# Starting credit of one on the semaphores that are waited on at layer offset zero, across all engines

A Trainium2 kernel in raw Bass, reviewed for correctness before it was run.

## The reference

~~~python
import jax, jax.numpy as jnp
from jax import lax
import numpy as np
D_MODEL = 2048
BATCH = 1
SEQ = 256
DEPTH = 2
D_MIX = D_MODEL
GROUP_W = D_MIX // 4
EPS = 1e-6
ROPE_THETA = 10000.0
RET_HEADS = 4
RET_HD = GROUP_W // RET_HEADS
RET_CHUNK = 128
GLA_HEADS = 4
GLA_DK = GROUP_W // 2 // GLA_HEADS
GLA_DV = GROUP_W // GLA_HEADS
GLA_GATE_RANK = 16
GLA_TAU = 16.0
GLA_CHUNK = 64
POOL_GROUPS = 4
POOL_GW = GROUP_W // POOL_GROUPS
POOL_WINDOWS = (2, 4, 8, 16)
MLA_HEADS = 4
MLA_NOPE = 128
MLA_ROPE = 64
MLA_V = GROUP_W // MLA_HEADS
MLA_Q_RANK = D_MODEL // 4
MLA_KV_RANK = D_MODEL // 8
MLA_QBLOCK = 128
SPLIT_SIZES = (
    GROUP_W, GROUP_W, GROUP_W, GROUP_W,
    GLA_HEADS * GLA_DK, GLA_HEADS * GLA_DK, GROUP_W, GROUP_W,
    GLA_GATE_RANK, GLA_GATE_RANK,
    GROUP_W, GROUP_W,
    MLA_Q_RANK, MLA_KV_RANK, MLA_ROPE, GROUP_W,
)
IN_COLS = sum(SPLIT_SIZES)
kernel_name = "bidir_hybrid_headgroup_block"
def _rmsnorm(x, g):
    xf = x.astype(jnp.float32)
    y = xf * lax.rsqrt(jnp.mean(xf * xf, axis=-1, keepdims=True) + EPS)
    return y * g.astype(jnp.float32)
def _rope_tables(dim, s):
    inv = 1.0 / (ROPE_THETA ** (jnp.arange(0, dim, 2, dtype=jnp.float32) / dim))
    ang = jnp.arange(s, dtype=jnp.float32)[:, None] * inv[None, :]
    return jnp.cos(ang), jnp.sin(ang)
def _rotate(x, cos, sin):
    half = x.shape[-1] // 2
    x1, x2 = x[..., :half], x[..., half:]
    return jnp.concatenate([x1 * cos - x2 * sin, x2 * cos + x1 * sin], axis=-1)
def _heads(t, h, d):
    b, s, _ = t.shape
    return t.reshape(b, s, h, d).transpose(0, 2, 1, 3)
def _head_rmsnorm(o, g):
    b, h, s, d = o.shape
    t = _rmsnorm(o.transpose(0, 2, 1, 3), g.reshape(h, d))
    return t.reshape(b, s, h * d)
def _retention_scan(q, k, v, gamma):
    b, h, s, dk = q.shape
    dv = v.shape[-1]
    c = RET_CHUNK
    n = s // c
    q = q.reshape(b, h, n, c, dk)
    k = k.reshape(b, h, n, c, dk)
    v = v.reshape(b, h, n, c, dv)
    log_g = jnp.log(gamma)
    idx = jnp.arange(c, dtype=jnp.float32)
    diff = idx[:, None] - idx[None, :]
    dmat = jnp.where(diff >= 0, jnp.exp(jnp.maximum(diff, 0.0)[None] * log_g[:, None, None]), 0.0)
    scores = jnp.einsum('bhnid,bhnjd->bhnij', q, k) * dmat[None, :, None]
    o_inner = jnp.einsum('bhnij,bhnje->bhnie', scores, v)
    k_dec = k * jnp.exp((c - 1 - idx)[None, :] * log_g[:, None])[None, :, None, :, None]
    kv = jnp.einsum('bhncd,bhnce->bhnde', k_dec, v)
    chunk_decay = jnp.exp(c * log_g)[:, None, None]
    def step(state, kv_n):
        return chunk_decay * state + kv_n, state
    _, s_before = lax.scan(step, jnp.zeros((b, h, dk, dv), jnp.float32), jnp.moveaxis(kv, 2, 0))
    s_before = jnp.moveaxis(s_before, 0, 2)
    q_dec = q * jnp.exp((idx + 1.0)[None, :] * log_g[:, None])[None, :, None, :, None]
    o_cross = jnp.einsum('bhncd,bhnde->bhnce', q_dec, s_before)
    return (o_inner + o_cross).reshape(b, h, s, dv)
def _gla_scan(q, k, v, log_a):
    b, h, s, dk = q.shape
    dv = v.shape[-1]
    c = GLA_CHUNK
    n = s // c
    q = q.reshape(b, h, n, c, dk)
    k = k.reshape(b, h, n, c, dk)
    v = v.reshape(b, h, n, c, dv)
    cum = jnp.cumsum(log_a.reshape(b, h, n, c, dk), axis=3)
    q_t = q * jnp.exp(cum)
    k_t = k * jnp.exp(-cum)
    mask = jnp.tril(jnp.ones((c, c), dtype=bool))
    scores = jnp.where(mask, jnp.einsum('bhnid,bhnjd->bhnij', q_t, k_t), 0.0)
    o_inner = jnp.einsum('bhnij,bhnje->bhnie', scores, v)
    last = cum[..., -1:, :]
    kv = jnp.einsum('bhncd,bhnce->bhnde', k * jnp.exp(last - cum), v)
    decay = jnp.exp(last[..., 0, :])
    def step(state, inp):
        kv_n, d_n = inp
        return d_n[..., None] * state + kv_n, state
    _, s_before = lax.scan(step, jnp.zeros((b, h, dk, dv), jnp.float32),
                           (jnp.moveaxis(kv, 2, 0), jnp.moveaxis(decay, 2, 0)))
    s_before = jnp.moveaxis(s_before, 0, 2)
    o_cross = jnp.einsum('bhncd,bhnde->bhnce', q_t, s_before)
    return (o_inner + o_cross).reshape(b, h, s, dv)
def _retention_branch(q, k, v, gate, norm_g, cos, sin):
    qh = _rotate(_heads(q, RET_HEADS, RET_HD), cos, sin)
    kh = _rotate(_heads(k, RET_HEADS, RET_HD), cos, sin) * (RET_HD ** -0.5)
    vh = _heads(v, RET_HEADS, RET_HD)
    gamma_f = 1.0 - 2.0 ** (-5.0 - jnp.arange(RET_HEADS, dtype=jnp.float32))
    gamma_b = gamma_f[::-1]
    o_f = _retention_scan(qh, kh, vh, gamma_f)
    o_b = jnp.flip(_retention_scan(jnp.flip(qh, 2), jnp.flip(kh, 2), jnp.flip(vh, 2), gamma_b), 2)
    return jax.nn.silu(gate) * _head_rmsnorm(o_f + o_b, norm_g)
def _gla_branch(q, k, v, gate, a_f, a_b, wa2_f, ba_f, wa2_b, ba_b, norm_g):
    qh = _heads(q, GLA_HEADS, GLA_DK) * (GLA_DK ** -0.5)
    kh = _heads(k, GLA_HEADS, GLA_DK)
    vh = _heads(v, GLA_HEADS, GLA_DV)
    la_f = _heads(jax.nn.log_sigmoid(a_f @ wa2_f + ba_f) / GLA_TAU, GLA_HEADS, GLA_DK)
    la_b = _heads(jax.nn.log_sigmoid(a_b @ wa2_b + ba_b) / GLA_TAU, GLA_HEADS, GLA_DK)
    o_f = _gla_scan(qh, kh, vh, la_f)
    o_b = jnp.flip(_gla_scan(jnp.flip(qh, 2), jnp.flip(kh, 2), jnp.flip(vh, 2), jnp.flip(la_b, 2)), 2)
    return jax.nn.silu(gate) * _head_rmsnorm(o_f + o_b, norm_g)
def _pool_branch(u, gate, pool_w, pool_scale):
    b, s, _ = u.shape
    ug = u.reshape(b, s, POOL_GROUPS, POOL_GW)
    cs = jnp.concatenate([jnp.zeros((b, 1, POOL_GROUPS, POOL_GW), jnp.float32),
                          jnp.cumsum(ug, axis=1)], axis=1)
    t = jnp.arange(s)
    outs = []
    for g, w_len in enumerate(POOL_WINDOWS):
        lo = jnp.clip(t - w_len // 2, 0, s)
        hi = jnp.clip(t + w_len // 2, 0, s)
        csg = cs[:, :, g]
        win_sum = jnp.take(csg, hi, axis=1) - jnp.take(csg, lo, axis=1)
        cnt = (hi - lo).astype(jnp.float32)[None, :, None]
        outs.append(win_sum / cnt - ug[:, :, g])
    pooled = jnp.stack(outs, axis=2)
    mixed = jnp.einsum('bsgc,gcd->bsgd', pooled, pool_w).reshape(b, s, GROUP_W)
    return jax.nn.silu(gate) * (mixed * pool_scale)
def _mla_branch(q_lat, kv_lat, k_pe, gate, q_norm_g, wq_b, kv_norm_g, wkv_b, qn_g, kn_g, cos, sin):
    b, s, _ = q_lat.shape
    q = (_rmsnorm(q_lat, q_norm_g) @ wq_b).reshape(b, s, MLA_HEADS, MLA_NOPE + MLA_ROPE)
    kv = (_rmsnorm(kv_lat, kv_norm_g) @ wkv_b).reshape(b, s, MLA_HEADS, MLA_NOPE + MLA_V)
    k_nope, v = kv[..., :MLA_NOPE], kv[..., MLA_NOPE:]
    k = jnp.concatenate([k_nope, jnp.broadcast_to(k_pe[:, :, None, :], (b, s, MLA_HEADS, MLA_ROPE))], axis=-1)
    q = _rmsnorm(q, qn_g)
    k = _rmsnorm(k, kn_g)
    c, sn = cos[:, None, :], sin[:, None, :]
    q = jnp.concatenate([q[..., :MLA_NOPE], _rotate(q[..., MLA_NOPE:], c, sn)], axis=-1)
    k = jnp.concatenate([k[..., :MLA_NOPE], _rotate(k[..., MLA_NOPE:], c, sn)], axis=-1)
    q = q.transpose(0, 2, 1, 3)
    k = k.transpose(0, 2, 1, 3)
    v = v.transpose(0, 2, 1, 3)
    scale = (MLA_NOPE + MLA_ROPE) ** -0.5
    nb = s // MLA_QBLOCK
    qb = q.reshape(b, MLA_HEADS, nb, MLA_QBLOCK, MLA_NOPE + MLA_ROPE).transpose(2, 0, 1, 3, 4)
    def attend(q_blk):
        sc = jnp.einsum('bhqd,bhkd->bhqk', q_blk, k).astype(jnp.float32) * scale
        p = jax.nn.softmax(sc, axis=-1)
        return jnp.einsum('bhqk,bhkd->bhqd', p, v)
    o = lax.map(attend, qb)
    o = o.transpose(1, 0, 3, 2, 4).reshape(b, s, MLA_HEADS * MLA_V)
    return jax.nn.silu(gate) * o
def setup_inputs(seed: int = 0) -> dict:
    key = jax.random.key(seed)
    ks = jax.random.split(key, 20)
    f32 = jnp.float32
    def nrm(k, shape, scale):
        return jax.random.normal(k, shape, f32) * scale
    def gain(k, shape):
        return 1.0 + 0.02 * jax.random.normal(k, shape, f32)
    return {
        "x": jax.random.normal(ks[0], (BATCH, SEQ, D_MODEL), f32),
        "norm_g": gain(ks[1], (DEPTH, D_MODEL)),
        "w_in": nrm(ks[2], (DEPTH, D_MODEL, IN_COLS), D_MODEL ** -0.5),
        "ret_norm_g": gain(ks[3], (DEPTH, GROUP_W)),
        "gla_wa2_f": nrm(ks[4], (DEPTH, GLA_GATE_RANK, GLA_HEADS * GLA_DK), GLA_GATE_RANK ** -0.5),
        "gla_ba_f": nrm(ks[5], (DEPTH, GLA_HEADS * GLA_DK), 0.1),
        "gla_wa2_b": nrm(ks[6], (DEPTH, GLA_GATE_RANK, GLA_HEADS * GLA_DK), GLA_GATE_RANK ** -0.5),
        "gla_ba_b": nrm(ks[7], (DEPTH, GLA_HEADS * GLA_DK), 0.1),
        "gla_norm_g": gain(ks[8], (DEPTH, GROUP_W)),
        "pool_w": nrm(ks[9], (DEPTH, POOL_GROUPS, POOL_GW, POOL_GW), POOL_GW ** -0.5),
        "pool_scale": gain(ks[10], (DEPTH, GROUP_W)),
        "mla_q_norm_g": gain(ks[11], (DEPTH, MLA_Q_RANK)),
        "mla_wq_b": nrm(ks[12], (DEPTH, MLA_Q_RANK, MLA_HEADS * (MLA_NOPE + MLA_ROPE)), MLA_Q_RANK ** -0.5),
        "mla_kv_norm_g": gain(ks[13], (DEPTH, MLA_KV_RANK)),
        "mla_wkv_b": nrm(ks[14], (DEPTH, MLA_KV_RANK, MLA_HEADS * (MLA_NOPE + MLA_V)), MLA_KV_RANK ** -0.5),
        "mla_qk_norm_q": gain(ks[15], (DEPTH, MLA_NOPE + MLA_ROPE)),
        "mla_qk_norm_k": gain(ks[16], (DEPTH, MLA_NOPE + MLA_ROPE)),
        "w_out": nrm(ks[17], (DEPTH, D_MIX, D_MODEL), D_MIX ** -0.5),
    }
def reference(x, norm_g, w_in, ret_norm_g, gla_wa2_f, gla_ba_f, gla_wa2_b, gla_ba_b, gla_norm_g,
              pool_w, pool_scale, mla_q_norm_g, mla_wq_b, mla_kv_norm_g, mla_wkv_b,
              mla_qk_norm_q, mla_qk_norm_k, w_out):
    s = x.shape[1]
    cos_r, sin_r = _rope_tables(RET_HD, s)
    cos_m, sin_m = _rope_tables(MLA_ROPE, s)
    points = [int(p) for p in np.cumsum(SPLIT_SIZES)[:-1]]
    for l in range(DEPTH):
        h = _rmsnorm(x, norm_g[l]).astype(x.dtype)
        z = (h @ w_in[l]).astype(jnp.float32)
        (rq, rk, rv, rg, gq, gk, gv, gg, ga_f, ga_b, pv, pg, mq, mkv, mkr, mg) = jnp.split(z, points, axis=-1)
        y_a = _retention_branch(rq, rk, rv, rg, ret_norm_g[l], cos_r, sin_r)
        y_b = _gla_branch(gq, gk, gv, gg, ga_f, ga_b, gla_wa2_f[l], gla_ba_f[l],
                          gla_wa2_b[l], gla_ba_b[l], gla_norm_g[l])
        y_c = _pool_branch(pv, pg, pool_w[l], pool_scale[l])
        y_d = _mla_branch(mq, mkv, mkr, mg, mla_q_norm_g[l], mla_wq_b[l], mla_kv_norm_g[l], mla_wkv_b[l],
                          mla_qk_norm_q[l], mla_qk_norm_k[l], cos_m, sin_m)
        y = jnp.concatenate([y_a, y_b, y_c, y_d], axis=-1).astype(x.dtype)
        x = x + y @ w_out[l]
    return x
_drawn_inputs = setup_inputs
def setup_inputs(seed=0):
    import zlib
    import numpy as np
    out = dict(_drawn_inputs(seed))
    spreads = {}
    factors = {'ret_norm_g': 7.433,
     'gla_ba_f': 4.872,
     'gla_ba_b': 4.912,
     'gla_norm_g': 7.328,
     'pool_scale': 8.0,
     'mla_q_norm_g': 8.0,
     'mla_kv_norm_g': 8.0,
     'mla_qk_norm_q': 8.0,
     'mla_qk_norm_k': 8.0}
    for name, (base, spread) in spreads.items():
        noise = np.random.default_rng([zlib.crc32(name.encode()), seed]).standard_normal(out[name].shape)
        drawn = base * np.exp(spread * noise) if base else spread * noise
        out[name] = __import__('jax').numpy.asarray(drawn.astype(out[name].dtype))
    for name, factor in factors.items():
        out[name] = (out[name] * factor).astype(out[name].dtype)
    return out
~~~

## The kernel before

This version passed the check below.

Parts that the change does not touch are left out, as marked.

~~~python
from contextlib import ExitStack
import concourse.bass as bass
from concourse import mybir
F32 = mybir.dt.float32
F32R = mybir.dt.float32r
I32 = mybir.dt.int32
ALU = mybir.AluOpType
ACT = mybir.ActivationFunctionType
AX_X = mybir.AxisListType.X
P = 128
D_MODEL, SEQ, DEPTH = 2048, 256, 2
MT = SEQ // P
KT = D_MODEL // P
GROUP_W = D_MODEL // 4
HEADS = 4
HD = GROUP_W // HEADS
GT = GROUP_W // P
EPS = 1e-6
GLA_DK, GLA_RANK, GLA_TAU, GLA_CHUNK = 64, 16, 16.0, 64
POOL_WINDOWS = (2, 4, 8, 16)
POOL_REACH = P + max(POOL_WINDOWS) // 2
NOPE, ROPE, Q_RANK, KV_RANK = 128, 64, 512, 256
QK_W = NOPE + ROPE
LAT_W = KV_RANK + 2 * GLA_RANK + ROPE
WA_ROW = 32
RING = 4
GRAN = 2 * 512
SLOT = {"D": 0, "C": GT, "B": 2 * GT, "A": 3 * GT}
STAGES = (
# ... lines 30 to 32 left out
    + [(n, 512, "x", 0, KT, 2) for n in ("pv", "pg", "gqk", "gv", "gg", "rq", "rk", "rv", "rg")]
    + [(f"out{i}", 512, "y", 0, KT, 2) for i in range(4)]
)
PLAN = []
END = {}
for s_, (n_, w_, t_, b_, k_, per_) in enumerate(STAGES):
    for q_ in range(k_ // per_):
        PLAN.append((s_, [b_ + per_ * q_ + i_ for i_ in range(per_)]))
    END[n_] = len(PLAN)
GRANULES = len(PLAN)
PER_RING = GRANULES // RING
assert GRANULES % RING == 0 and len(STAGES) % 2 == 0
STAGE_OF = {n_: s_ for s_, (n_, *_) in enumerate(STAGES)}
CONSTS, nc_ = {}, 0
for n_, w_ in (("ident", P), ("tri_f", P), ("tri_b", P), ("after", P), ("before", P),
               ("decay", HEADS * 3 * P), ("rcos", MT * HD // 2), ("rsin", MT * HD // 2),
               ("mcos", MT * ROPE // 2), ("msin", MT * ROPE // 2), ("mnsin", MT * ROPE // 2),
               ("band", 4 * MT * POOL_REACH)):
    CONSTS[n_] = (nc_, w_)
    nc_ += w_
CONST_W = nc_
G_NORM, G_Y, G_QN, G_KVN, G_QK = 0, KT, 2 * KT, 2 * KT + 4, 2 * KT + 6
GAIN_W = 2 * KT + 8
M_POOL, M_WA, M_ROPE = 0, GROUP_W, 2 * GROUP_W
MAT_W = 2 * GROUP_W + 2 * ROPE
class Signal:
    def __init__(self, sem, per_layer):
        self.sem, self.per_layer = sem, per_layer
    def at(self, l, n):
        return l * self.per_layer + n
def build(nc, x_in, stream, mats_in, gains_in, consts_in, out):
    with ExitStack() as ctx:
        def sb(name, shape, dt=F32):
            return ctx.enter_context(nc.sbuf_tensor(name, shape, dt))
        def signal(name, per_layer):
            return Signal(ctx.enter_context(nc.semaphore(name)), per_layer)
        raw = [sb(f"raw{r}", [P, GRAN]) for r in range(RING)]
        hi = [sb(f"hi{r}", [P, GRAN], F32R) for r in range(RING)]
        lo = [sb(f"lo{r}", [P, GRAN], F32R) for r in range(RING)]
        xT_hi = sb("xT_hi", [P, KT, SEQ], F32R)
        xT_lo = sb("xT_lo", [P, KT, SEQ], F32R)
        yT_hi = sb("yT_hi", [P, KT, SEQ], F32R)
        yT_lo = sb("yT_lo", [P, KT, SEQ], F32R)
        x = sb("x", [P, MT, D_MODEL])
        consts = sb("consts", [P, CONST_W])
        gains_all = sb("gains_all", [P, DEPTH * GAIN_W])
        gains = sb("gains", [P, GAIN_W])
        mats = sb("mats", [P, MAT_W])
        rope_tab = sb("rope_tab", [P, 2, 2, MT, ROPE])
        gate0 = sb("gate0", [P, MT, GROUP_W])
        gate1 = sb("gate1", [P, MT, GROUP_W])
        aT = sb("aT", [P, MT, P])
        q_heads = sb("q_heads", [P, 2, 2, 2, SEQ])
        k_dec = sb("k_dec", [P, 2, 2, 2 * P])
        keep_bits = sb("keep_bits", [P, 2, P], I32)
        work = sb("work", [P, 8448])
        stat = sb("stat", [P, 64])
        def const(name):
            at, w = CONSTS[name]
            return consts[:, at:at + w]
        def area(at, width, pattern=None, **sizes):
            v = work[:, at:at + width]
            return v.rearrange(pattern, **sizes) if pattern else v
        zq = area(0, 1024, "p (m c) -> p m c", m=MT)
        zlat = area(1024, MT * LAT_W, "p (m c) -> p m c", m=MT)
# ... lines 98 to 124 left out
        rot_a = area(3072, 1024, "p (n c) -> p n c", n=MT * HEADS)
        sq_a = area(3072, 512)
        kT_a = area(4096, 1024, "p (h t) -> p h t", h=HEADS)
        z_rk = area(5120, 1024, "p (m c) -> p m c", m=MT)
        v_a = area(6144, 1024, "p (m c) -> p m c", m=MT)
        cols, cols_d = iter(range(64)), iter(range(1728, 1792))
        def stats(n):
            at = [next(cols) for _ in range(n)][0]
            return stat[:, at:at + n]
        def stats_d(n):
            at = [next(cols_d) for _ in range(n)][0]
            return work[:, at:at + n]
        x_sq = stats(MT * 4).rearrange("p (m c) -> p m c", m=MT)
        x_ms, x_rs = stats(MT), stats(MT)
        lq_sq, lq_ms, lq_rs = stats(MT), stats(MT), stats(MT)
        lk_sq, lk_ms, lk_rs, kpe_sq = stats(MT), stats(MT), stats(MT), stats(MT)
        q_sq, q_rs, k_sq, k_rs = stats_d(8), stats_d(8), stats_d(8), stats_d(8)
        q_ms, k_ms = q_sq, k_sq
        top, neg_top, p_sum, p_inv = stats_d(8), stats_d(8), stats_d(8), stats_d(8)
        o_sq, o_ms, o_rs = stats(8), stats(8), stats(8)
        minus_half = stats(8)
        pair = [[ctx.enter_context(nc.psum_tensor(f"pair{a}{m}", [P, 512], F32)) for m in range(MT)]
                for a in range(2)]
        bank = [ctx.enter_context(nc.psum_tensor(f"bank{b}", [P, 512], F32)) for b in range(4)]
        loaded = [signal(f"loaded{r}", 16 * PER_RING) for r in range(RING)]
        rounded = [signal(f"rounded{r}", PER_RING) for r in range(RING)]
        split = [signal(f"split{r}", PER_RING) for r in range(RING)]
        multiplied = [signal(f"multiplied{r}", PER_RING) for r in range(RING)]
        taken = [signal(f"taken{a}", len(STAGES)) for a in range(2)]
        x_loaded = [signal(f"x_loaded{c}", 0) for c in range(4)]
        ident_loaded = signal("ident_loaded", 0)
        gains_loaded = signal("gains_loaded", 0)
        consts_loaded = signal("consts_loaded", 0)
        mats_loaded = signal("mats_loaded", 16)
        stored = signal("stored", 0)
        cleared = signal("cleared", 0)
        bits_ready = signal("bits_ready", 2)
        added = [signal(f"added{c}", MT) for c in range(4)]
        gains_ready = signal("gains_ready", 1)
        act_step = signal("act_step", 4)
        dve_step = signal("dve_step", 24)
        pool_step = signal("pool_step", 0)
        tabs_ready = signal("tabs_ready", 6)
        x_filled, xT_rounded, xT_ready = signal("x_filled", 8), signal("xT_rounded", KT), signal("xT_ready", KT)
        x_squared, x_ms_ready, x_rs_ready = signal("x_squared", 8), signal("x_ms_ready", 1), signal("x_rs_ready", 1)
        zq_ready, zlat_ready = signal("zq_ready", MT), signal("zlat_ready", MT)
        lq_squared, lq_ms_ready, lq_rs_ready = signal("lq_squared", MT), signal("lq_ms_ready", 1), signal("lq_rs_ready", 1)
        lk_squared, lk_ms_ready, lk_rs_ready = signal("lk_squared", 2 * MT), signal("lk_ms_ready", 1), signal("lk_rs_ready", 1)
        lq_filled, lqT_rounded, lqT_ready = signal("lq_filled", 2), signal("lqT_rounded", 4), signal("lqT_ready", 4)
        lk_filled, lkT_rounded, lkT_ready = signal("lk_filled", 1), signal("lkT_rounded", 2), signal("lkT_ready", 2)
        aT_filled, aT_ready = signal("aT_filled", 1), signal("aT_ready", 1)
        gate0_ready, gate1_ready = signal("gate0_ready", 2 * MT), signal("gate1_ready", 2 * MT)
        q_ready, kv_ready = signal("q_ready", 2 * MT), signal("kv_ready", 2 * MT)
        q_squared, q_ms_ready, q_rs_ready = signal("q_squared", MT), signal("q_ms_ready", 1), signal("q_rs_ready", 1)
        k_squared, k_ms_ready, k_rs_ready = signal("k_squared", MT), signal("k_ms_ready", 1), signal("k_rs_ready", 1)
        q_sq_read = signal("q_sq_read", 4)
        ob_sq_read, oa_sq_read = signal("ob_sq_read", 2), signal("oa_sq_read", 2)
        q_scaled, k_scaled = signal("q_scaled", 1), signal("k_scaled", 1)
        q_turned, k_turned = signal("q_turned", 1), signal("k_turned", 1)
        tq_filled, qT_rounded, qT_ready = signal("tq_filled", 2), signal("qT_rounded", 2), signal("qT_ready", 2)
        tk_filled, kT_rounded, kT_ready = signal("tk_filled", 2), signal("kT_rounded", 2), signal("kT_ready", 2)
        tr_filled, qr_ready, krT_ready = signal("tr_filled", 2), signal("qr_ready", 2), signal("krT_ready", 1)
        sd_filled, top_ready, probs_ready = signal("sd_filled", 4), signal("top_ready", 4), signal("probs_ready", 8)
        inv_ready = signal("inv_ready", 1)
        pt_filled, probsT_ready, pv_done = signal("pt_filled", 4), signal("probsT_ready", 4), signal("pv_done", 4)
        yD_ready, yD_filled = signal("yD_ready", 8), signal("yD_filled", 2)
        yTD_rounded, yTD_ready = signal("yTD_rounded", 4), signal("yTD_ready", 4)
        u_ready, cp_filled, pooled_ready = signal("u_ready", MT), signal("cp_filled", 2), signal("pooled_ready", 2)
        cm_filled, yC_ready, yC_filled = signal("cm_filled", 2), signal("yC_ready", 2), signal("yC_filled", 2)
        yTC_rounded, yTC_ready = signal("yTC_rounded", 4), signal("yTC_ready", 4)
        zb_ready, v_b_ready = signal("zb_ready", MT), signal("v_b_ready", MT)
        la_filled, soft_ready, la_ready = signal("la_filled", 2), signal("soft_ready", 2), signal("la_ready", 2)
        cum_filled, e_ready = signal("cum_filled", 2), signal("e_ready", 4)
        rem_filled, e_rem_ready = signal("rem_filled", 2), signal("e_rem_ready", 2)
        tb_filled, q_b_ready, k_b_ready = signal("tb_filled", 2), signal("q_b_ready", 4), signal("k_b_ready", 2)
        k_dec_ready = signal("k_dec_ready", 4)
        sb_filled, picked_ready, score_b_ready = signal("sb_filled", 4), signal("picked_ready", 4), signal("score_b_ready", 2)
        kv_filled, kv_kept, state_ready = signal("kv_filled", 6), signal("kv_kept", 12), signal("state_ready", 8)
        ob_filled, ob_squared, ob_ms_ready, ob_rs_ready = (
            signal("ob_filled", 2), signal("ob_squared", 2), signal("ob_ms_ready", 1), signal("ob_rs_ready", 1))
        yB_ready, yB_filled = signal("yB_ready", 8), signal("yB_filled", 2)
        yTB_rounded, yTB_ready = signal("yTB_rounded", 4), signal("yTB_ready", 4)
        z_rq_ready, z_rk_ready, v_a_ready = signal("z_rq_ready", MT), signal("z_rk_ready", MT), signal("v_a_ready", MT)
        rq_turned, rk_turned = signal("rq_turned", 2), signal("rk_turned", 2)
        aq_filled, qT_a_ready = signal("aq_filled", 2), signal("qT_a_ready", 2)
        ak_filled, kT_a_ready = signal("ak_filled", 2), signal("kT_a_ready", 2)
        sa_filled, score_a_ready = signal("sa_filled", 4), signal("score_a_ready", 4)
        oa_filled, oa_squared, oa_ms_ready, oa_rs_ready = (
            signal("oa_filled", 2), signal("oa_squared", 2), signal("oa_ms_ready", 1), signal("oa_rs_ready", 1))
        yA_ready, yA_filled = signal("yA_ready", 8), signal("yA_filled", 2)
        yTA_rounded, yTA_ready = signal("yTA_rounded", 4), signal("yTA_ready", 4)
        def bcast(ap, axis, n):
            shape = list(ap.shape)
            assert shape[axis] == 1
            shape[axis] = n
            return ap.broadcast_to(shape)
        def per_head(s):
            return s.rearrange("p (m h o) -> p m h o", m=MT, o=1)
        block = ctx.enter_context(nc.Block())
        @block.sync
        def _(sp):
            with sp.Fori(0, DEPTH) as l:
                sp.wait_ge(cm_filled.sem, cm_filled.at(l, 0))
                sp.wait_ge(la_ready.sem, la_ready.at(l, 0))
                sp.dma_start(mats[:], mats_in[l]).then_inc(mats_loaded.sem, 16)
                with sp.Fori(0, PER_RING) as k:
                    for r in range(RING):
                        sp.wait_ge(split[r].sem, l * PER_RING + k)
                        sp.dma_start(raw[r][:], stream[l, k, r]).then_inc(loaded[r].sem, 16)
            for c in range(4):
                sp.wait_ge(added[c].sem, DEPTH * MT)
                sp.dma_start(out.rearrange("(m p) (c n) -> c p m n", p=P, c=4)[c],
                             x[:, :, c * 512:(c + 1) * 512]).then_inc(stored.sem, 16)
            sp.wait_ge(stored.sem, 64)
        @block.tensor
        def _(pe):
            pe.wait_ge(ident_loaded.sem, 16)
            ident = const("ident")
            with pe.Fori(0, DEPTH) as l:
                pos = [0]
                def wait(sig, n):
                    pe.wait_ge(sig.sem, sig.at(l, n))
                def granules(upto):
                    for j in range(pos[0], upto):
                        s, slots = PLAN[j]
                        name, width, src, base, n_slots, per = STAGES[s]
                        a, r = s % 2, j % RING
                        first = slots[0] == base
                        if first:
                            wait(taken[a], MT * (s // 2))
                        if name == "mq":
                            wait(xT_ready, slots[-1] + 1)
                        if name == "wq0" and first:
                            wait(lqT_ready, 4)
                        if name == "wkv0" and first:
                            wait(lkT_ready, 2)
                        if name == "out0" and slots[0] % GT == 0:
                            wait((yTD_ready, yTC_ready, yTB_ready, yTA_ready)[slots[0] // GT], 4)
                        wait(split[r], j // RING + 1)
                        t_hi, t_lo = (xT_hi, xT_lo) if src == "x" else (yT_hi, yT_lo)
                        for i, slot in enumerate(slots):
                            w_hi = hi[r][:, i * 512:i * 512 + width]
                            w_lo = lo[r][:, i * 512:i * 512 + width]
                            for m in range(MT):
# ... lines 269 to 274 left out
                                mm = nc.tensor.matmul(acc, a_lo, w_hi, start=False, stop=last)
                        mm.then_inc(multiplied[r].sem, 1)
                    pos[0] = upto
                def turn(b, tiles):
                    for i, tile in enumerate(tiles):
                        t = nc.tensor.transpose(bank[b][:, i * P:(i + 1) * P], tile, ident)
                    return t
                def turn_x(f):
                    turn(f % 4, [x[:, m, kt * P:(kt + 1) * P] for kt in (2 * f, 2 * f + 1)
                                 for m in range(MT)]).then_inc(x_filled.sem, 1)
                for f in range(8):
                    if f == 0:
                        wait(yA_ready, 0)
                    if f == 2:
                        wait(yTA_ready, 0)
                    if f >= 4:
                        wait(xT_ready, 2 * (f - 4) + 2)
                    if f % 2 == 0:
                        pe.wait_ge(x_loaded[f // 2].sem, 16)
                        wait(added[f // 2], 0)
                    turn_x(f)
                    if f == 5:
# ... lines 297 to 397 left out
                wait(u_ready, MT)
                pe.wait_ge(consts_loaded.sem, 16)
                band = const("band").rearrange("p (g s t) -> p g s t", g=4, s=MT)
                for f in range(2):
# ... lines 402 to 413 left out
                for m in range(MT):
                    for g in range(4):
                        mm = nc.tensor.matmul(bank[2 + m][:, g * P:(g + 1) * P],
                                              pooledT[:, g, m * P:(m + 1) * P],
                                              mats[:, M_POOL + g * P:M_POOL + (g + 1) * P],
                                              start=True, stop=True)
                    mm.then_inc(cm_filled.sem, 1)
                granules(63)
                wait(yC_ready, 2)
                turn_y(0, gate1, yC_filled)
                wait(aT_ready, 1)
                for m in range(MT):
                    nc.tensor.matmul(bank[2 + m][:], aT[:, m, :], mats[:, M_WA:M_WA + GROUP_W],
                                     start=True, stop=True).then_inc(la_filled.sem, 1)
                granules(68)
                wait(la_ready, 2)
                wait(yTC_ready, 4)
                for d, tri in enumerate(("tri_f", "tri_b")):
# ... lines 432 to 449 left out
                def scores_b(m):
                    for d in range(2):
                        if m == 0:
                            wait(e_rem_ready, d + 1)
                        for f in range(2):
                            mm = nc.tensor.matmul(
                                bank[(2 + 2 * m + d) % 4][:, f * SEQ:(f + 1) * SEQ],
                                e_neg[:, d, f, m * P:(m + 1) * P],
                                q_heads[:, d, f, :, m * P:(m + 1) * P], start=True, stop=True)
                        mm.then_inc(sb_filled.sem, 1)
                wait(q_b_ready, 4)
                wait(k_b_ready, 2)
# ... lines 462 to 471 left out
                wait(k_dec_ready, 2)
                wait(picked_ready, 3)
                outer_kv(0, 2, 0, 0, 0)
                outer_kv(1, 3, 0, 1, 0)
                outer_kv(2, 0, 0, 1, 1)
                granules(78)
                wait(k_dec_ready, 4)
                wait(picked_ready, 4)
                outer_kv(3, 1, 1, 0, 0)
                wait(kv_kept, 4)
                outer_kv(4, 2, 1, 1, 1)
                outer_kv(5, 3, 1, 0, 1)
                granules(82)
                wait(score_b_ready, 2)
                wait(state_ready, 8)
                wait(kv_kept, 12)
# ... lines 488 to 531 left out
                                              start=True, stop=True)
                    mm.then_inc(sa_filled.sem, 1)
                granules(100)
                wait(v_a_ready, MT)
                wait(score_a_ready, 4)
                for m in range(MT):
                    for h in range(HEADS):
                        for j in range(MT):
                            mm = nc.tensor.matmul(bank[m][:, h * HD:(h + 1) * HD],
                                                  score_a[:, h, j, m * P:(m + 1) * P],
                                                  v_a[:, j, h * HD:(h + 1) * HD],
                                                  start=(h == 0 and j == 0), stop=(h == 3 and j == 1),
                                                  skip_group_check=True)
                    mm.then_inc(oa_filled.sem, 1)
                granules(109)
                wait(yA_ready, 8)
                turn_y(2, gate1, yA_filled)
                granules(GRANULES)
        @block.scalar
        def _(act):
            act.dma_start(const("ident"), consts_in[:, 0:P]).then_inc(ident_loaded.sem, 16)
            act.dma_start(gains_all[:], gains_in).then_inc(gains_loaded.sem, 16)
            for c in range(4):
                act.dma_start(x[:, :, c * 512:(c + 1) * 512],
                              x_in.rearrange("(m p) (c n) -> c p m n", p=P, c=4)[c]).then_inc(x_loaded[c].sem, 16)
            act.dma_start(consts[:, P:], consts_in[:, P:]).then_inc(consts_loaded.sem, 16)
            def square_x(c):
                for m in range(MT):
                    nc.scalar.activation(bank_free_scratch(m), x[:, m, c * 512:(c + 1) * 512], ACT.Square,
                                         accum_out=x_sq[:, m, c:c + 1]).then_inc(x_squared.sem, 1)
            def bank_free_scratch(m):
                return gate0[:, m, :]
            for c in range(3):
                act.wait_ge(x_loaded[c].sem, 16)
                if c > 0:
                    act.wait_ge(x_squared.sem, 2 * c)
                square_x(c)
            with act.Fori(0, DEPTH) as l:
                pos, step = [0], [0]
                def wait(sig, n):
                    act.wait_ge(sig.sem, sig.at(l, n))
                def splits(upto):
                    for j in range(pos[0], upto):
                        r = j % RING
                        wait(loaded[r], 16 * (j // RING + 1))
                        wait(multiplied[r], j // RING)
                        per, width = len(PLAN[j][1]), STAGES[PLAN[j][0]][1]
                        cut = [t[r][:].rearrange("p (i n) -> p i n", i=2)[:, 0:per, 0:width] for t in (hi, raw)]
                        nc.scalar.activation(cut[0], cut[1], ACT.Copy).then_inc(rounded[r].sem, 1)
                    pos[0] = upto
                def chained(ins):
                    step[0] += 1
                    ins.then_inc(act_step.sem, 1)
                    wait(act_step, step[0])
                def stage_done(name):
                    wait(multiplied[(END[name] - 1) % RING], (END[name] - 1) // RING + 1)
                def take(name, dst, rs, ready, func=ACT.Copy, cols=512):
                    stage_done(name)
# ... lines 590 to 594 left out
                    for m in range(MT):
                        act.sem_inc(taken[a].sem, 1)
                take_n = {"mq": 2, "lat": 2, "mg": 2, "wq0": 2, "wq1": 4, "wkv0": 2, "wkv1": 4, "pv": 2,
                          "pg": 2, "gqk": 2, "gv": 2, "gg": 4, "rq": 2, "rk": 2, "rv": 2, "rg": 4}
# ... lines 599 to 610 left out
                splits(6)
                wait(added[3], 0)
                act.wait_ge(x_loaded[3].sem, 16)
                wait(x_squared, 6)
                square_x(3)
# ... lines 616 to 634 left out
                if True:
                    act.wait_ge(cleared.sem, 5)
                nc.scalar.activation(aT[32:64, :, :], bank[3][32:64, 0:MT * P].rearrange("p (m t) -> p m t", m=MT),
                                     ACT.Copy).then_inc(aT_ready.sem, 1)
# ... lines 639 to 678 left out
                wait(tr_filled, 1)
                act.wait_ge(cleared.sem, 5)
                for i in range(2):
                    nc.scalar.activation(q_heads[64 * i:64 * i + 64, 0, :, i, :],
# ... lines 683 to 709 left out
                splits(65)
                round_tiles(0, yC_filled, yTC_rounded, yT_hi, 0, G_Y + SLOT["C"], slot0=SLOT["C"])
                for m in range(MT):
                    wait(la_filled, m + 1)
                    chained(nc.scalar.activation(la[:, m, :], bank[2 + m][:], ACT.Abs))
                for m in range(MT):
                    chained(nc.scalar.activation(la[:, m, :], la[:, m, :], ACT.Exp, scale=-1.0))
                for m in range(MT):
                    nc.scalar.activation(la[:, m, :], la[:, m, :], ACT.Ln, bias=1.0).then_inc(soft_ready.sem, 1)
                splits(66)
                take("gv", lambda m: v_b[:, m, :], x_rs, v_b_ready)
# ... lines 721 to 748 left out
                splits(82)
                wait(yC_filled, 2)
                take("rq", lambda m: gate1[:, m, :], x_rs, z_rq_ready)
                splits(84)
# ... lines 753 to 765 left out
                splits(96)
                for f in range(2):
                    wait(ak_filled, f + 1)
                    nc.scalar.activation(kT_a[:, 2 * f:2 * f + 2, :].rearrange("p h t -> p (h t)"), bank[2 + f][:],
                                         ACT.Copy).then_inc(kT_a_ready.sem, 1)
                splits(98)
                take("rv", lambda m: v_a[:, m, :], x_rs, v_a_ready)
                splits(102)
                for m in range(MT):
                    wait(oa_filled, m + 1)
                    if m:
                        wait(oa_sq_read, m)
                    nc.scalar.activation(sq_a, bank[m][:], ACT.Square).then_inc(oa_squared.sem, 1)
                splits(106)
                take("rg", lambda m: gate1[:, m, :], x_rs, gate1_ready, func=ACT.Silu)
                splits(111)
                round_tiles(0, yA_filled, yTA_rounded, yT_hi, 2, G_Y + SLOT["A"], slot0=SLOT["A"])
                for c in range(3):
                    splits(114 + 8 * c)
                    wait(added[c], MT)
                    act.wait_ge(x_squared.sem, x_squared.at(l, 8 + 2 * c))
                    square_x(c)
                splits(GRANULES)
                assert step[0] == act_step.per_layer, step[0]
        @block.vector
        def _(dve):
            with dve.Fori(0, DEPTH) as l:
                pos, step = [0], [0]
                def wait(sig, n):
                    dve.wait_ge(sig.sem, sig.at(l, n))
                def splits(upto):
                    for j in range(pos[0], upto):
                        r = j % RING
                        wait(rounded[r], j // RING + 1)
                        per, width = len(PLAN[j][1]), STAGES[PLAN[j][0]][1]
                        cut = [t[r][:].rearrange("p (i n) -> p i n", i=2)[:, 0:per, 0:width] for t in (lo, raw, hi)]
                        nc.vector.tensor_tensor(cut[0], cut[1], cut[2].bitcast(F32), ALU.subtract
                                                ).then_inc(split[r].sem, 1)
                    pos[0] = upto
                def chained(ins):
                    step[0] += 1
                    ins.then_inc(dve_step.sem, 1)
                    wait(dve_step, step[0])
                def lo_tiles(rounded_, ready, dst_hi, dst_lo, b0, gain, n_banks=2, slot0=0, r0=0):
                    for f in range(n_banks):
                        wait(rounded_, r0 + 2 * f + 2)
                        for i in range(2):
                            kt = 2 * f + i
                            nc.vector.scalar_tensor_tensor(
                                out=dst_lo[:, slot0 + kt, :], in0=bank[(b0 + f) % 4][:, i * SEQ:(i + 1) * SEQ],
                                scalar=gains[:, gain + kt:gain + kt + 1], in1=dst_hi[:, slot0 + kt, :].bitcast(F32),
                                op0=ALU.mult, op1=ALU.subtract).then_inc(ready.sem, 1)
                def mean_square(sq, ms, width, ready):
                    nc.vector.tensor_scalar(ms, sq, 1.0 / width, EPS, ALU.mult, ALU.add).then_inc(ready.sem, 1)
                dve.wait_ge(gains_loaded.sem, 16)
                wait(yTA_rounded, 0)
                nc.vector.tensor_copy(gains[:], gains_all[:, bass.ds(l * GAIN_W, GAIN_W)]).then_inc(gains_ready.sem, 1)
                splits(4)
# ... lines 824 to 834 left out
                lo_tiles(lqT_rounded, lqT_ready, yT_hi, yT_lo, 0, G_QN, slot0=SLOT["B"])
                dve.wait_ge(consts_loaded.sem, 16)
                wait(score_b_ready, 0)
                for d, tri in enumerate(("tri_f", "tri_b")):
                    nc.vector.tensor_scalar(keep_bits[:, d, :], const(tri), -1.0, None, ALU.mult
# ... lines 840 to 876 left out
                def table(which, part, n):
                    return bcast(rope_tab[:, which, part].rearrange("p m (o c) -> p m o c", o=1), 2, n)
                chained(nc.vector.tensor_tensor(qr[:], q_sb[:, :, :, NOPE:], table(0, 0, HEADS), ALU.mult))
                for a in range(2):
# ... lines 881 to 947 left out
                for m in range(MT):
                    wait(cm_filled, m + 1)
                    nc.vector.tensor_tensor(gate1[:, m, :], bank[2 + m][:], gate1[:, m, :], ALU.mult
                                            ).then_inc(yC_ready.sem, 1)
                splits(65)
                lo_tiles(yTC_rounded, yTC_ready, yT_hi, yT_lo, 0, G_Y + SLOT["C"], slot0=SLOT["C"])
                for m in range(MT):
                    wait(soft_ready, m + 1)
                    nc.vector.scalar_tensor_tensor(out=la[:, m, :], in0=bank[2 + m][:], scalar=0.0, in1=la[:, m, :],
                                                   op0=ALU.min, op1=ALU.subtract).then_inc(la_ready.sem, 1)
                splits(72)
                wait(tb_filled, 1)
# ... lines 960 to 978 left out
                wait(e_rem_ready, 2)
                dve.wait_ge(cleared.sem, 5)
                decay_k(0)
                wait(bits_ready, 2)
                def pick(m):
                    for d, dst in enumerate((score_b[:, m], picked)):
                        wait(sb_filled, 2 * m + d + 1)
                        if m == 1 and d == 1:
                            wait(score_b_ready, 1)
                        nc.vector.tensor_tensor(
                            dst.bitcast(I32), bank[(2 + 2 * m + d) % 4][:].rearrange("p (h i) -> p h i", h=HEADS).bitcast(I32),
                            bcast(keep_bits[:, d:d + 1, :], 1, HEADS), ALU.bitwise_and).then_inc(picked_ready.sem, 1)
                    wait(picked_ready, 2 * m + 2)
                    nc.vector.tensor_tensor(score_b[:, m], score_b[:, m], picked[:], ALU.add
                                            ).then_inc(score_b_ready.sem, 1)
                splits(76)
                pick(0)
# ... lines 996 to 1020 left out
                def turn_heads(z, z_ready, rot, turned):
# ... lines 1022 to 1025 left out
                    def tab(name, n):
                        return bcast(const(name).rearrange("p (m o c) -> p m o c", m=MT, o=1), 2, n)
                    chained(nc.vector.tensor_tensor(rr, zz, tab("rcos", 2 * HEADS), ALU.mult))
                    za = z[:].rearrange("p m (h a c) -> p m h a c", h=HEADS, a=2)
# ... lines 1030 to 1067 left out
                for m in range(MT):
                    gated(m, gate1, m, o_rs, yA_ready)
                splits(111)
                lo_tiles(yTA_rounded, yTA_ready, yT_hi, yT_lo, 2, G_Y + SLOT["A"], slot0=SLOT["A"])
                for c in range(4):
                    splits(min(114 + 8 * c, GRANULES))
                    j = END[f"out{c}"] - 1
                    wait(multiplied[j % RING], j // RING + 1)
                    for m in range(MT):
                        at = x[:, m, c * 512:(c + 1) * 512]
                        nc.vector.tensor_tensor(at, pair[STAGE_OF[f"out{c}"] % 2][m][:], at, ALU.add
                                                ).then_inc(added[c].sem, 1)
                    wait(added[c], MT)
                    for m in range(MT):
                        dve.sem_inc(taken[STAGE_OF[f"out{c}"] % 2].sem, 1)
                assert step[0] == dve_step.per_layer, step[0]
        @block.gpsimd
        def _(pool):
# ... lines 1086 to 1090 left out
            pool.memset(aT[64:65, :, :], 1.0).then_inc(cleared.sem, 1)
            with pool.Fori(0, DEPTH) as l:
                def wait(sig, n):
                    pool.wait_ge(sig.sem, sig.at(l, n))
                def rsqrt(ms, rs, ms_ready, rs_ready):
                    wait(ms_ready, 1)
# ... lines 1097 to 1120 left out
def shape_constants():
# ... lines 1122 to 1142 left out
    def angles(dim):
        inv = (1.0 / (np.float32(10000.0) ** (np.arange(0, dim, 2, dtype=np.float32) / np.float32(dim)))).astype(np.float32)
        a = (np.arange(SEQ, dtype=np.float32)[:, None] * inv[None, :]).astype(np.float64)
        return a.reshape(MT, P, dim // 2).transpose(1, 0, 2)
    put("rcos", np.cos(angles(HD)))
    put("rsin", np.sin(angles(HD)))
# ... lines 1149 to 1160 left out
    put("band", cut)
    return c.astype(np.float32)
def lay_out(a):
    import numpy as np
# ... lines 1165 to 1169 left out
    y_rows = [g * GROUP_W for g in (3, 2, 1, 0)]
    stream = np.zeros((DEPTH, GRANULES, P, 2, 512), np.float32)
    for l in range(DEPTH):
        j = 0
        for name, width, src, base, n_slots, per in STAGES:
            if name.startswith("out"):
                c = int(name[3:])
# ... lines 1177 to 1185 left out
            j += n_slots // per
    stream = stream.reshape(DEPTH, PER_RING, RING, P, GRAN)
    def columns(v):
        return v.reshape(-1, P).T
    gains = np.zeros((P, DEPTH, GAIN_W), np.float32)
    mats = np.zeros((DEPTH, P, MAT_W), np.float32)
    for l in range(DEPTH):
        gains[:, l] = np.concatenate([
            columns(a["norm_g"][l]), np.ones((P, GT), np.float32), columns(a["pool_scale"][l]),
# ... lines 1195 to 1204 left out
        mats[l, :, M_ROPE + ROPE:] = a["mla_qk_norm_k"][l][NOPE:]
    return {"x_in": a["x"].reshape(SEQ, D_MODEL), "stream": stream, "mats_in": mats,
            "gains_in": gains.reshape(P, DEPTH * GAIN_W), "consts_in": shape_constants()}
def kernel(**inputs):
    import numpy as np
# ... lines 1210 to 1214 left out
    args = [nc.dram_tensor(n, v.shape, F32, kind="ExternalInput").ap() for n, v in arrays.items()]
    out = nc.dram_tensor("out", (SEQ, D_MODEL), F32, kind="ExternalOutput").ap()
    build(nc, *args, out)
    result = run_bass_kernel_spmd(nc, [arrays], core_ids=[0])
    return result.results[0]["out"].reshape(1, SEQ, D_MODEL)
~~~

## The change

Several semaphores guard buffers reused from one layer to the next, and in layer 0 their waits were for the value zero. The change gives each of them a starting credit of one. The engine that owns the semaphore raises it before its layer loop, and `Signal.at` adds `primed` to every threshold. Each wait then has a real increment behind it from the first trip, with the dependencies between engines unchanged. Two sync-engine waits that computed their thresholds by hand are moved to `at`.

~~~diff
--- before.py
+++ after.py
@@ -55,18 +55,18 @@
 GAIN_W = 2 * KT + 8
 M_POOL, M_WA, M_ROPE = 0, GROUP_W, 2 * GROUP_W
 MAT_W = 2 * GROUP_W + 2 * ROPE
 class Signal:
-    def __init__(self, sem, per_layer):
-        self.sem, self.per_layer = sem, per_layer
+    def __init__(self, sem, per_layer, primed):
+        self.sem, self.per_layer, self.primed = sem, per_layer, primed
     def at(self, l, n):
-        return l * self.per_layer + n
+        return l * self.per_layer + (n + self.primed)
 def build(nc, x_in, stream, mats_in, gains_in, consts_in, out):
     with ExitStack() as ctx:
         def sb(name, shape, dt=F32):
             return ctx.enter_context(nc.sbuf_tensor(name, shape, dt))
-        def signal(name, per_layer):
-            return Signal(ctx.enter_context(nc.semaphore(name)), per_layer)
+        def signal(name, per_layer, primed=0):
+            return Signal(ctx.enter_context(nc.semaphore(name)), per_layer, primed)
         raw = [sb(f"raw{r}", [P, GRAN]) for r in range(RING)]
         hi = [sb(f"hi{r}", [P, GRAN], F32R) for r in range(RING)]
         lo = [sb(f"lo{r}", [P, GRAN], F32R) for r in range(RING)]
         xT_hi = sb("xT_hi", [P, KT, SEQ], F32R)
@@ -147,20 +147,20 @@
                 for a in range(2)]
         bank = [ctx.enter_context(nc.psum_tensor(f"bank{b}", [P, 512], F32)) for b in range(4)]
         loaded = [signal(f"loaded{r}", 16 * PER_RING) for r in range(RING)]
         rounded = [signal(f"rounded{r}", PER_RING) for r in range(RING)]
-        split = [signal(f"split{r}", PER_RING) for r in range(RING)]
-        multiplied = [signal(f"multiplied{r}", PER_RING) for r in range(RING)]
-        taken = [signal(f"taken{a}", len(STAGES)) for a in range(2)]
+        split = [signal(f"split{r}", PER_RING, primed=1) for r in range(RING)]
+        multiplied = [signal(f"multiplied{r}", PER_RING, primed=1) for r in range(RING)]
+        taken = [signal(f"taken{a}", len(STAGES), primed=1) for a in range(2)]
         x_loaded = [signal(f"x_loaded{c}", 0) for c in range(4)]
         ident_loaded = signal("ident_loaded", 0)
         gains_loaded = signal("gains_loaded", 0)
         consts_loaded = signal("consts_loaded", 0)
         mats_loaded = signal("mats_loaded", 16)
         stored = signal("stored", 0)
         cleared = signal("cleared", 0)
         bits_ready = signal("bits_ready", 2)
-        added = [signal(f"added{c}", MT) for c in range(4)]
+        added = [signal(f"added{c}", MT, primed=1) for c in range(4)]
         gains_ready = signal("gains_ready", 1)
         act_step = signal("act_step", 4)
         dve_step = signal("dve_step", 24)
         pool_step = signal("pool_step", 0)
@@ -189,17 +189,17 @@
         pt_filled, probsT_ready, pv_done = signal("pt_filled", 4), signal("probsT_ready", 4), signal("pv_done", 4)
         yD_ready, yD_filled = signal("yD_ready", 8), signal("yD_filled", 2)
         yTD_rounded, yTD_ready = signal("yTD_rounded", 4), signal("yTD_ready", 4)
         u_ready, cp_filled, pooled_ready = signal("u_ready", MT), signal("cp_filled", 2), signal("pooled_ready", 2)
-        cm_filled, yC_ready, yC_filled = signal("cm_filled", 2), signal("yC_ready", 2), signal("yC_filled", 2)
+        cm_filled, yC_ready, yC_filled = signal("cm_filled", 2, primed=1), signal("yC_ready", 2), signal("yC_filled", 2)
         yTC_rounded, yTC_ready = signal("yTC_rounded", 4), signal("yTC_ready", 4)
         zb_ready, v_b_ready = signal("zb_ready", MT), signal("v_b_ready", MT)
-        la_filled, soft_ready, la_ready = signal("la_filled", 2), signal("soft_ready", 2), signal("la_ready", 2)
+        la_filled, soft_ready, la_ready = signal("la_filled", 2), signal("soft_ready", 2), signal("la_ready", 2, primed=1)
         cum_filled, e_ready = signal("cum_filled", 2), signal("e_ready", 4)
         rem_filled, e_rem_ready = signal("rem_filled", 2), signal("e_rem_ready", 2)
         tb_filled, q_b_ready, k_b_ready = signal("tb_filled", 2), signal("q_b_ready", 4), signal("k_b_ready", 2)
         k_dec_ready = signal("k_dec_ready", 4)
-        sb_filled, picked_ready, score_b_ready = signal("sb_filled", 4), signal("picked_ready", 4), signal("score_b_ready", 2)
+        sb_filled, picked_ready, score_b_ready = signal("sb_filled", 4), signal("picked_ready", 4), signal("score_b_ready", 2, primed=1)
         kv_filled, kv_kept, state_ready = signal("kv_filled", 6), signal("kv_kept", 12), signal("state_ready", 8)
         ob_filled, ob_squared, ob_ms_ready, ob_rs_ready = (
             signal("ob_filled", 2), signal("ob_squared", 2), signal("ob_ms_ready", 1), signal("ob_rs_ready", 1))
         yB_ready, yB_filled = signal("yB_ready", 8), signal("yB_filled", 2)
@@ -210,10 +210,10 @@
         ak_filled, kT_a_ready = signal("ak_filled", 2), signal("kT_a_ready", 2)
         sa_filled, score_a_ready = signal("sa_filled", 4), signal("score_a_ready", 4)
         oa_filled, oa_squared, oa_ms_ready, oa_rs_ready = (
             signal("oa_filled", 2), signal("oa_squared", 2), signal("oa_ms_ready", 1), signal("oa_rs_ready", 1))
-        yA_ready, yA_filled = signal("yA_ready", 8), signal("yA_filled", 2)
-        yTA_rounded, yTA_ready = signal("yTA_rounded", 4), signal("yTA_ready", 4)
+        yA_ready, yA_filled = signal("yA_ready", 8, primed=1), signal("yA_filled", 2)
+        yTA_rounded, yTA_ready = signal("yTA_rounded", 4, primed=1), signal("yTA_ready", 4, primed=1)
         def bcast(ap, axis, n):
             shape = list(ap.shape)
             assert shape[axis] == 1
             shape[axis] = n
@@ -228,17 +228,19 @@
                 sp.wait_ge(la_ready.sem, la_ready.at(l, 0))
                 sp.dma_start(mats[:], mats_in[l]).then_inc(mats_loaded.sem, 16)
                 with sp.Fori(0, PER_RING) as k:
                     for r in range(RING):
-                        sp.wait_ge(split[r].sem, l * PER_RING + k)
+                        sp.wait_ge(split[r].sem, split[r].at(l, k))
                         sp.dma_start(raw[r][:], stream[l, k, r]).then_inc(loaded[r].sem, 16)
             for c in range(4):
-                sp.wait_ge(added[c].sem, DEPTH * MT)
+                sp.wait_ge(added[c].sem, added[c].at(DEPTH, 0))
                 sp.dma_start(out.rearrange("(m p) (c n) -> c p m n", p=P, c=4)[c],
                              x[:, :, c * 512:(c + 1) * 512]).then_inc(stored.sem, 16)
             sp.wait_ge(stored.sem, 64)
         @block.tensor
         def _(pe):
+            for sig in (*multiplied, cm_filled):
+                pe.sem_inc(sig.sem, 1)
             pe.wait_ge(ident_loaded.sem, 16)
             ident = const("ident")
             with pe.Fori(0, DEPTH) as l:
                 pos = [0]
@@ -554,8 +556,10 @@
             for c in range(4):
                 act.dma_start(x[:, :, c * 512:(c + 1) * 512],
                               x_in.rearrange("(m p) (c n) -> c p m n", p=P, c=4)[c]).then_inc(x_loaded[c].sem, 16)
             act.dma_start(consts[:, P:], consts_in[:, P:]).then_inc(consts_loaded.sem, 16)
+            for sig in (*taken, yTA_rounded):
+                act.sem_inc(sig.sem, 1)
             def square_x(c):
                 for m in range(MT):
                     nc.scalar.activation(bank_free_scratch(m), x[:, m, c * 512:(c + 1) * 512], ACT.Square,
                                          accum_out=x_sq[:, m, c:c + 1]).then_inc(x_squared.sem, 1)
@@ -788,8 +792,10 @@
                 splits(GRANULES)
                 assert step[0] == act_step.per_layer, step[0]
         @block.vector
         def _(dve):
+            for sig in (*split, *added, yA_ready, yTA_ready, la_ready, score_b_ready):
+                dve.sem_inc(sig.sem, 1)
             with dve.Fori(0, DEPTH) as l:
                 pos, step = [0], [0]
                 def wait(sig, n):
                     dve.wait_ge(sig.sem, sig.at(l, n))
~~~

## The check

The check is the build for the chip, then a run in the instruction-level simulator with its race detector on. The run must end, and the outputs must be finite and agree with the reference within bounds. The ways it can end:

A. it passes
B. a data race: two accesses to the same memory (SBUF, PSUM or DRAM) that nothing orders, a PSUM bank conflict among them
C. a semaphore race: a wait that different increments can meet, or an increment or clear that is not ordered with a wait and can change what the wait sees
D. deadlock or hang: instructions wait on each other for ever, whether the build finds the cycle, the simulator stops, or the run times out
E. NaN or inf turns up in an output or on the way
F. wrong values: finite, but they differ from the reference by more than the check allows
G. a read of memory that was never written or still holds another tile's data, or an access out of bounds
H. the build refuses the kernel: no space, an operand or instruction that the hardware rules do not allow, or a check of the builder such as low-precision accumulation
I. the chip stops the program with an error

## The review, before the run

The change moves no data, so tiles, banks, shapes and arithmetic are as before. What can break is a semaphore whose credit and thresholds disagree, a credit that comes too late, or a credit from an engine not ordered with the other increments.

**Credits against declarations.** These are declared `primed=1`: `split` (4), `multiplied` (4), `taken` (2), `added` (4), `cm_filled`, `la_ready`, `score_b_ready`, `yA_ready`, `yTA_rounded`, `yTA_ready`.
- The tensor engine raises `(*multiplied, cm_filled)`, 5 increments.
- The scalar engine raises `(*taken, yTA_rounded)`, 3 increments.
- The vector engine raises `(*split, *added, yA_ready, yTA_ready, la_ready, score_b_ready)`, 12 increments.

That makes 20 declared and 20 raised. All stand outside `Fori(0, DEPTH)`, so each happens once.

**Thresholds.** Each engine's `wait` goes through `sig.at(l, n)`, which adds the credit.
- The hand-computed waits on primed semaphores were `split[r].sem, l * PER_RING + k` and `added[c].sem, DEPTH * MT`. Both are converted.
- `added[c].at(DEPTH, 0)` is 2·2+1 = 5, which is the credit plus two layers of two.
- The raw waits still visible are on `x_loaded`, `x_squared`, `cleared`, `ident_loaded`, `gains_loaded`, `consts_loaded` and `stored`. None of these is primed.
- `split[r].at(l, k)` becomes `l * PER_RING + (k + 1)`, still a sum of loop variables and an integer.

**Ring.**
- The first DMA into slot r waits for `split` ≥ 1, which is the credit alone.
- The tensor engine's first use waits for `j // RING + 1`, now 2, so the credit cannot pass for a real split.
- The scalar engine's first rounding waits for `multiplied` ≥ 1, and `stage_done` asks one more than before.
- In layer 1 the first load needs PER_RING+1, so all of layer 0 is still covered.

**Several incrementers.** `taken` is raised by the scalar engine in `take` and by the vector engine after each out stage.
- The credit comes first in the scalar engine's program order.
- The vector engine's increments follow `wait(multiplied[...])` on an out stage, which the tensor engine starts only after earlier scalar takes.
- The credit therefore precedes every other increment. The wait for 1 means the credit, and the wait for 3 means the credit plus one take.
- The other primed semaphores are raised by the engine that primes them, as far as shown: `multiplied` and `cm_filled` on matmuls, and `split`, `added`, `la_ready` and `score_b_ready` on vector operations. `lo_tiles` raises `yTA_ready`, `gated` is given `yA_ready`, and `round_tiles` is given `yTA_rounded`.
- A standalone increment does not wait for earlier engine work, but nothing with data to protect precedes these credits.

**Deadlock at start.** Waits that used to be for 0 are now real.
- The tensor engine credits before `pe.wait_ge(ident_loaded.sem, 16)`, and the vector engine credits first of all.
- The scalar engine credits after issuing its DMAs and before any wait.
- The sync engine's `cm_filled.at(0, 0)` = 1 and `la_ready.at(0, 0)` = 1 need only these credits. No credit depends on a wait.

**Layer crossing.**
- `mats` in layer 1 waits for `cm_filled` ≥ 3 and `la_ready` ≥ 3, the credit plus two real increments each.
- `wait(yA_ready, 0)` asks 9, `yTA_rounded` asks 5, `yTA_ready` asks 5 and `score_b_ready` asks 3. Each is one full layer plus the credit.
- Inside a layer, `wait(score_b_ready, 1)` in `pick` asks 2, so it still needs the first sum.

**Names and API.** The loop variable `sig` does not disturb `wait(sig, n)`. `sem_inc` was already used on the scalar and vector engines; the tensor engine's use is new, but it is the same plain sequencer operation.

**Least trust.** The omitted lines deserve the least trust. A raw `.sem` wait there on a primed semaphore would pass one increment early and open a data race. The raw waits visible on primed semaphores were all converted, and the rest of the style goes through `wait`.

Chances: A 93%, B 2%, C 2%, D 1%, E 0.3%, F 0.5%, G 0.3%, H 0.7%, I 0.2%.

Forecast: A.

## The result

The version passed the check.

## Which parts matter

Each of these was run through the same check:

- the change without its part at lines 232 to 241 (from `sp.wait_ge(split[r].sem, l * PER_RING + k)`) of the kernel before: deadlocked ("DeadlockException: Deadlock detected! / simulate(): machine quiescent with 10 timeline(s) still parked — deadlock: /   core 0 I-166: parked on SemWait { wait: SyncWait { sync_type: semaphore, id: 140, ant_name: Some("xT_ready"), wait_mode: sem_ge_reg, wait_value: None, wait_reg: Some("PE_tmp_162") }, receive_overhead_ns: 12 }")
- the change without its part at lines 558 to 792 (from `def square_x(c):`) of the kernel before: deadlocked ("DeadlockException: Deadlock detected! / simulate(): machine quiescent with 6 timeline(s) still parked — deadlock: /   core 0 I-138: parked on SemWait { wait: SyncWait { sync_type: semaphore, id: 247, ant_name: Some("yA_ready"), wait_mode: sem_ge_reg, wait_value: None, wait_reg: Some("PE_tmp_135") }, receive_overhead_ns: 12 }")

## Why

**Credits and thresholds agree.** `Signal.at` now returns `l * self.per_layer + (n + self.primed)`. Twenty semaphores are declared `primed=1`. Three loops placed before `Fori(0, DEPTH)` raise them: 5 on the tensor engine, 3 on the scalar engine and 12 on the vector engine. Threshold and count rise by the same one, so every wait shown means what it meant before. On a primed semaphore, a wait for offset 0 in layer 0 now needs 1, which is the credit.

**The credits are needed, and the runs with a part left out show it.** The part at lines 232 to 241 holds the two converted sync waits and also the tensor loop over `(*multiplied, cm_filled)`. Without it, sync's first wait, `cm_filled.at(0, 0)` = 1, has no credit behind it.
- Sync meets that wait before any `stream` DMA, so `loaded` never rises.
- The scalar engine's `splits` then stays at `wait(loaded[r], ...)`, and the vector engine's `splits(4)` stays at `rounded`.
- The tensor engine passes f = 0 to 3. At f = 4 it meets `wait(xT_ready, ...)`, its first wait on that semaphore. No increment of `xT_ready` stands before `splits(4)` in the vector code shown; its producer is in omitted lines.
- The real increments of `cm_filled` come later in the tensor engine's order than that wait, so the cycle closes. The message names `xT_ready` on the tensor engine.

The part at lines 558 to 792 holds the scalar and vector credits. Without it, the tensor engine meets `wait(yA_ready, 0)`, now a wait for 1, at f = 0 before its first transpose.
- The real increments, in `gated(m, gate1, m, o_rs, yA_ready)`, come near the end of the vector engine's trip.
- The vector engine itself meets `wait(yTA_rounded, 0)` before its first split, also without a credit.
- Sync is held at `la_ready.at(0, 0)` = 1.

The message names `yA_ready`.

**The hand-written waits.** `split[r].sem, l * PER_RING + k` left as it was would have let the credit stand for one real split. The second load of a slot, k = 1, could then overwrite `raw[r]` before the vector engine had read it. `added[c].sem, DEPTH * MT` is 4, which the credit and three adds reach, so a store could start before the last add. Both now use `at`; the store waits for 5. These slips were not run alone. In the first run above sync stops before either wait, so that run does not test them.

**Two engines raising one semaphore.** `taken` is raised by the scalar engine and, for the out stages, by the vector engine. The vector increments follow `wait(multiplied[j % RING], j // RING + 1)` on the out stage. The tensor engine starts that stage only after `wait(taken[a], MT * (s // 2))`, which already counts the credit and the earlier takes. The full run raised no race report.

**Once, outside the loop.** Had the credits stood inside `Fori`, layer 1 would have held one more than its thresholds assume, and its guards would have opened one increment early. This was not run.

**Not settled.** Each left-out part removed several credits at once, so no run shows that any single one is needed. Raw waits in the omitted lines are covered only by the pass. Nothing shown tells whether the change gains anything, since the version before it also passed.

## On a chip

No chip run is shown. By the PSUM page of the Trainium skill, an increment on a sequencer instruction can fire while earlier engine work is still in flight; the credits signal no earlier work, so that does not endanger them. The thresholds are absolute counts, so the kernel also relies on its semaphores being zero at the start; no clear of them stands in the code shown.

## The review in hindsight

The review forecast a pass, and that was right. Two steps decided it. The first matched the 20 declarations with `primed=1` against the three `sem_inc` loops and found both hand-computed waits converted: "`added[c].at(DEPTH, 0)` is 2·2+1 = 5". The second, "Deadlock at start", saw that waits once met by zero had become real: sync needs `cm_filled` ≥ 1 and `la_ready` ≥ 1 before any load, "No credit depends on a wait." The two deadlocks with credits removed confirm that reading.

The argument on `taken`, the one primed semaphore shown with two incrementing engines, was traced through the waits and not assumed. The review placed its remaining doubt in raw `.sem` waits in the omitted lines, which was fair; the pass shows none that the check catches. No real flaw stands out.

## What to carry to other kernels

When a semaphore gets a starting credit, list three sets and compare them: the declarations that carry it, the increments that supply it, and every threshold, hand-computed ones above all. In both runs here credited thresholds without their credits deadlocked, because a wait for zero had become a wait for one whose real increments come later in the same cycle of waits. Check that each credit is issued before its engine's first wait, and once only, outside the loop.
